# A change to a kernel

A Trainium2 kernel in Tile. Each change is traced through the code before it is run; then its result is given, and at the end why.

## The inputs

From the reference program:

~~~python
D_MODEL = 1024
BATCH = 1
SEQ = 512
DEPTH = 1
EPS = 1e-6
POOL_WINDOWS = (2, 4, 8, 16)
POOL_GROUPS = 4
POOL_WIDTH = D_MODEL // 2
POOL_GROUP_DIM = POOL_WIDTH // POOL_GROUPS
DN_HEADS = 8
DN_HEAD_DIM = 128
DN_WIDTH = DN_HEADS * DN_HEAD_DIM
CONV_WIDTH = 4
CHUNK = 64
PEER_HEADS = 8
N_KEYS = 128
N_EXPERTS = N_KEYS * N_KEYS
PEER_TOPK = 16
PEER_HALF = 128
PEER_QUERY_DIM = 2 * PEER_HALF
PEER_BLOCK = 64
SPLIT_POINTS = (
    POOL_WIDTH,
    POOL_WIDTH + 3 * DN_WIDTH,
    POOL_WIDTH + 4 * DN_WIDTH,
    POOL_WIDTH + 4 * DN_WIDTH + DN_HEADS,
    POOL_WIDTH + 4 * DN_WIDTH + 2 * DN_HEADS,
    POOL_WIDTH + 4 * DN_WIDTH + 2 * DN_HEADS + D_MODEL,
)
IN_COLS = POOL_WIDTH + 4 * DN_WIDTH + 2 * DN_HEADS + 2 * D_MODEL
SSD_HEADS = 16
SSD_HEAD_DIM = 64
SSD_INNER = SSD_HEADS * SSD_HEAD_DIM
SSD_GROUPS = 2
SSD_STATE = 128
SSD_CONV = 4
SSD_SCAN_CHUNK = CHUNK
CONV_DIM = SSD_INNER + 2 * SSD_GROUPS * SSD_STATE
SB_HEADS = 16
SB_HEAD_DIM = 64
SB_BLOCK = 128
def setup_inputs(seed=0):
    out = dict(first_inputs(seed))
    for name, value in second_inputs(seed + 1).items():
        if name != "x":
            out[name + "_2"] = value
    return out
def setup_inputs(seed=0):
    import zlib
    import numpy as np
    out = dict(_drawn_inputs(seed))
    spreads = {}
    factors = {'b_gate_2': 8.0, 'conv_b_2': 3.309}
    for name, (base, spread) in spreads.items():
        noise = np.random.default_rng([zlib.crc32(name.encode()), seed]).standard_normal(out[name].shape)
        drawn = base * np.exp(spread * noise) if base else spread * noise
        out[name] = __import__('jax').numpy.asarray(drawn.astype(out[name].dtype))
    for name, factor in factors.items():
        out[name] = (out[name] * factor).astype(out[name].dtype)
    return out
~~~

## The kernel

This version passes the check below. Parts that the changes do not touch are left out, as marked.

~~~python
from collections import deque
from contextlib import ExitStack
from itertools import zip_longest
import numpy as np
import concourse.bass as bass
import concourse.tile as tile
from concourse import mybir
F32 = mybir.dt.float32
F32R = mybir.dt.float32r
F16 = mybir.dt.float16
BF = mybir.dt.bfloat16
I32 = mybir.dt.int32
U32 = mybir.dt.uint32
AF = mybir.ActivationFunctionType
OP = mybir.AluOpType
AX = mybir.AxisListType
PSUM = bass.MemoryType.PSUM
# ... lines 18 to 20 left out
S, D = 512, 1024
NT = 4
# ... lines 23 to 32 left out
class Engine:
    def __init__(self, k, i, eng, per_elem):
        self.k, self.i, self.eng, self.per_elem, self.last = k, i, eng, per_elem, []
    def __getattr__(self, name):
        f = getattr(self.eng, name)
        if name == "dma_start" or not callable(f):
            return f
        def call(*args, **kw):
# ... lines 41 to 43 left out
            named = [(i == 0 and "out" not in kw, v) for i, v in enumerate(args)]
            named += [(key in ("out", "accum_out"), v) for key, v in kw.items()]
            for out, ap in named:
# ... lines 47 to 49 left out
                if ap.name in self.last and not out:
                    chained = 0.125
                by, end = k.ready.get(ap.name, (None, 0.0))
                if by != self.i:
                    start = max(start, end)
                if out:
                    outs.append(ap.name)
            cost = 0.07 + 0.065 * ("accum_out" in kw) + chained + n * self.per_elem
            self.last = outs
            k.done[self.i] = end = max(k.done[self.i], k.t, start) + cost
            for name in outs:
                k.ready[name] = self.i, end + 0.1
            return f(*args, **kw)
        return call
class Core:
    def __init__(self, k, nc):
        self.nc = nc
        self.vector, self.scalar = Engine(k, 0, nc.vector, 0.00106), Engine(k, 1, nc.scalar, 0.0009)
    def __getattr__(self, name):
        return getattr(self.nc, name)
class K:
    def __init__(self, tc, ctx, a, plan=None):
        self.tc, self.ctx, self.a = tc, ctx, a
        self.done, self.ready, self.counting, self.forced = [0.0, 0.0], {}, True, False
        self.nc = Core(self, tc.nc)
        self.n = 0
        self.plan, self.rec, self.late_low = plan, [], None
# ... lines 77 to 85 stand in the diff
    def dump(self, name, ap):
        if name in self.a:
            self.nc.sync.dma_start(out=self.a[name], in_=ap)
    def spawn(self, gen, delay=0.0, slack=1.5):
        task = [gen, self.t + delay, slack]
        self.bg.append(task)
        return task
    def when(self, t):
        while self.t < t and not self.forced:
            yield t - self.t
    def dve(self, lat=0.2):
        return self.when(self.done[0] + lat)
    def act(self, lat=0.2):
        return self.when(self.done[1] + lat)
    def step(self, task):
        try:
            d = next(task[0])
        except StopIteration:
            self.bg.remove(task)
            return False
        task[1] = max(task[1], self.t - task[2]) + d
        return True
    def pump(self):
        if self.nest:
            return
        self.nest = True
        for task in list(self.bg):
# ... lines 113 to 115 left out
    def drain(self, task):
        nested, self.nest = self.nest, True
        forced, self.forced = self.forced, self.forced or nested
        while task in self.bg:
            if task[1] > self.t and not nested:
                self.t = task[1]
                for o in list(self.bg):
                    if o is not task:
# ... lines 124 to 139 left out
    def tr(self, ps, src, ident):
        self.nc.tensor.transpose(ps, src, ident)
        self.t += 0.11
        self.ready[ps.name] = None, self.t + 0.2
    @staticmethod
    def all(steps):
        for _ in steps:
            pass
    def rsqrt(self, pool, out, v, tag):
        self.all(self.rsqrt_steps(pool, out, v, tag))
# ... lines 150 to 160 left out
    def normed(self, v, pairs, two):
# ... lines 162 to 166 left out
        for k, (dst, src) in enumerate(pairs):
            if two and k % 2:
                self.nc.scalar.activation(dst, src, AF.Copy, scale=rs[:, k:k + 1])
            else:
                self.nc.vector.tensor_scalar(dst, src, rs[:, k:k + 1], None, op0=OP.mult)
# ... lines 172 to 177 left out
    def split(self, src, hi, lo, scale=None):
        nc = self.nc
        if scale is None:
            nc.scalar.copy(hi, src)
            nc.vector.tensor_tensor(lo, src, hi.bitcast(F32), OP.subtract)
        else:
            nc.scalar.activation(hi, src, AF.Copy if isinstance(scale, float) else AF.Identity, scale=scale)
            nc.vector.scalar_tensor_tensor(out=lo, in0=src, scalar=scale, in1=hi.bitcast(F32),
                                           op0=OP.mult, op1=OP.subtract)
    def fetch(self, i):
        if self.plan is None or i in self.fetched or i >= len(self.plan) or not self.raws:
            return
        name, idx = self.plan[i]
        src = self.a[name][idx]
        raw = self.raws.popleft()
        if len(src.shape) == 3:
            src = src.rearrange("p c w -> p (c w)")
        self.nc.sync.dma_start(out=raw, in_=src)
        self.fetched[i] = raw
    def part(self, i):
        if i in self.parted:
            return
        self.parted.add(i)
        if self.plan is not None:
            if i < len(self.plan):
                self.emit_part(i)
            return
        self.done[1] = max(self.done[1], self.t) + 0.07 + 1024 * self.nc.scalar.per_elem
        if self.l_dve(i):
            self.done[0] = max(self.done[0], self.t, self.done[1] + 0.1) + 0.07 + 1024 * self.nc.vector.per_elem
    def emit_part(self, i):
# ... lines 209 to 215 stand in the diff
        self.nc.scalar.copy(h, raw)
        eng = self.nc.vector if self.l_dve(i) else self.nc.gpsimd
        low = lambda: eng.tensor_tensor(l, raw, h.bitcast(F32), OP.subtract)
        low() if self.late_low is None else self.late_low.append(low)
        self.parts[i] = (h, l)
        self.fetched[i] = None
        if self.more or any(raw is r for r in self.raw2):
            self.raws.append(raw)
    def ahead(self, part=True):
        if part:
            self.part(self.cur + 1)
        if self.plan is not None:
            for k in range(self.cur + 2, self.cur + 8):
                self.fetch(k)
    def slab(self, name, *idx):
        i = self.cur
        self.cur += 1
        self.rec.append((name, idx))
        assert self.plan is None or self.plan[i] == (name, idx)
        self.part(i)
        if self.plan is None:
            self.plan, self.counting = self.rec, False
            self.emit_part(i)
            self.plan, self.counting = None, True
        h, l = self.parts.pop(i)
        src = self.a[name][idx]
        if len(src.shape) == 3:
            c = src.shape[1]
            return h.rearrange("p (c w) -> p c w", c=c), l.rearrange("p (c w) -> p c w", c=c)
        return h, l
    def mm3(self, ps, terms, mid=None):
# ... lines 247 to 256 left out
    def proj_feat(self, name, idxs, act, consume, bufs=2, mid=None):
# ... lines 258 to 261 left out
        if self.pending:
# ... lines 263 to 265 left out
            pss = [self.pmm.tile([128, 512], F32, name=self.nm("pf"), tag=tag[0], bufs=tag[1]) for _ in first]
            lag = (2, lag)
            tok = lambda x, half: x.rearrange("p (n t) -> p n t", n=NT)[:, half[0]:half[1] + 1:half[1] - half[0], :]
            for s in range(16 + lag[1]):
                if s == max(lag[1] - 4, 1):
                    hl.append(self.slab(name, first[1]))
                    self.cur -= 1
                if s == 10 and self.spare:
                    self.part(self.cur + 1)
                if s == 8:
                    self.all(self.prep.pop(0))
                if s < 16:
                    feat(s % 8, halves[s // 8])
                for jj in range(2):
                    k = s - lag[jj]
                    if 0 <= k < 16:
                        h, l = hl[jj]
                        c, half = k % 8, halves[k // 8]
                        for n, (x, y) in enumerate(((l, ah), (h, al), (h, ah))):
                            self.mm(tok(pss[jj], half), x[:, c, :], tok(y[:, c, :], half), start=(k == 0 and n == 0),
                                    stop=(k == 15 and n == 2), skip_group_check=True)
                    if k == 15:
                        self.ahead()
                        self.cur += 1 - jj
                        consume(jj, pss[jj])
                if s and self.prep and next(self.prep[0], self) is self:
                    self.prep.pop(0) if s > 8 else None
            while self.prep:
                self.all(self.prep.pop(0))
        for i in idxs:
            h, l = self.slab(name, i)
            kc, w = h.shape[1], h.shape[2]
            for jj in range(w // 128):
                ps = self.pmm.tile([128, 512], F32, name=self.nm("pf"), tag="mm", bufs=bufs)
# ... lines 300 to 305 left out
    def proj_tok(self, name, i, act, consume, tag=("mm", 2), last=False):
        ah, al = act
        per = 1 if last else 2
        pst = [self.pmm.tile([128, per, 256], F32, name=self.nm("pt"), tag=tag[0], bufs=tag[1])
               for _ in range(NT // per)]
        hl = {}
        order = [(hf, t) for hf in range(2) for t in range(NT)]
        if last:
            order.insert(6, order.pop(3))
        for hf, t in order:
            if hf not in hl:
                hl[hf] = self.slab(name, i, hf)
                if last and hf:
                    self.cur -= 1
            h, l = hl[hf]
            sl = slice(t * 128, t * 128 + 128)
            for c in range(4):
                lh, ll = ah[:, 4 * hf + c, sl], al[:, 4 * hf + c, sl]
                for n, (x, y) in enumerate(((ll, h), (lh, l), (lh, h))):
                    self.mm(pst[t // per][:, t % per, :], x, y[:, c, :],
                            start=(hf == 0 and c == 0 and n == 0 and t % per == 0),
                            stop=(hf == 1 and c == 3 and n == 2 and t % per == per - 1),
                            skip_group_check=True)
            self.pump()
            if t == NT - 1:
                self.ahead(not last or hf == 0)
                if last and hf == 0:
                    self.cur += 1
            if hf == 1 and t % per == per - 1:
# ... lines 335 to 346 stand in the diff
        self.nc.vector.scalar_tensor_tensor(out=dst, in0=dst, scalar=1.0, in1=ps, op0=OP.add, op1=OP.mult)
    def softplus(self, pool, out, x, tag):
        nc = self.nc
        shp = list(x.shape)
        def T():
            return pool.tile(shp, F32, name=self.nm("sp"), tag=tag + str(T.k), bufs=1)
        T.k = 0
        ab = T(); T.k = 1
        e = T(); T.k = 2
        s = T(); T.k = 3
        s2 = T(); T.k = 4
        q = T()
        nc.scalar.activation(ab, x, AF.Abs)
        nc.scalar.activation(e, ab, AF.Exp, scale=-1.0)
        nc.vector.tensor_scalar(s, e, 2.0, None, op0=OP.add)
        nc.vector.reciprocal(s, s)
        nc.vector.tensor_tensor(s, s, e, OP.mult)
        nc.vector.tensor_tensor(s2, s, s, OP.mult)
        nc.vector.tensor_scalar(q, s2, 2.0 / 15, 2.0 / 13, op0=OP.mult, op1=OP.add)
        for k in (11, 9, 7, 5, 3, 1):
            nc.vector.tensor_tensor(q, q, s2, OP.mult)
            nc.vector.tensor_scalar(q, q, 2.0 / k, None, op0=OP.add)
        nc.vector.tensor_tensor(q, q, s, OP.mult)
        nc.vector.scalar_tensor_tensor(out=out, in0=x, scalar=0.0, in1=q, op0=OP.max, op1=OP.add)
    def consts(self):
        nc, a = self.nc, self.a
        self.ctx.enter_context(self.tc.manual_schedule())
        cp = self.ctx.enter_context(self.tc.tile_pool(name="consts", bufs=1))
        self.cp = cp
        self.ident = cp.tile([128, 128], F32, name="ident")
        self.vec = cp.tile([128, V_N], F32, name="vec")
        self.wp = self.ctx.enter_context(self.tc.tile_pool(name="weights", bufs=1))
# ... lines 379 to 382 left out
        self.big = self.ctx.enter_context(self.tc.tile_pool(name="big", bufs=1))
    def more_consts(self):
# ... lines 385 to 396 left out
        nc.vector.tensor_copy(self.identb, self.ident)
        yield
        self.pick = cp.tile([128, 16], F32R, name="pick")
        nc.vector.tensor_tensor(self.pick, self.ident[:, 0:16], self.ident[:, 32:48], OP.add)
        self.fold = cp.tile([128, 16], F32, name="fold")
        nc.vector.tensor_tensor(self.fold, self.ident[:, 0:16], self.ident[:, 16:32], OP.add)
# ... lines 403 to 409 left out
    def block1(self):
        with self.tc.tile_pool(name="block1sm", bufs=1) as self.sm:
            self.block1_()
    def block1_(self):
        nc, a, tc = self.nc, self.a, self.tc
        vec = self.vec
        with ExitStack() as ctx:
            big = self.big
            self.pmm = ctx.enter_context(tc.tile_pool(name="b1ps", bufs=1, space=PSUM))
# ... lines 419 to 425 left out
            def norm(t0):
                for t in (t0, t0 + 1):
                    nc.sync.dma_start(out=x_t[:, t, :], in_=a["x"][t * 128:(t + 1) * 128, :])
                    if t == 0:
                        nc.sync.dma_start(out=self.ident, in_=a["c_ident"])
# ... lines 431 to 440 left out
            def narrow_cols():
# ... lines 442 to 445 left out
                self.split(ws, whl[:, :, 0:16], whl[:, :, 16:32])
# ... lines 447 to 453 left out
            self.late_low = []
            self.part(0)
            self.prep = [second, self.more_consts(), narrow_cols()]
            self.all(first)
            for low in self.late_low:
                low()
            self.late_low = None
# ... lines 461 to 465 left out
            def ba():
                pba = self.pmm.tile([128, NT, 16], F32, name="pba", tag="sc", bufs=4)
# ... lines 468 to 482 left out
            def gate_b(i):
# ... lines 484 to 489 left out
                def put_g(j, ps):
                    nc.scalar.activation(sg, ps, AF.Tanh, scale=0.5)
# ... lines 492 to 502 left out
            for i in range(8):
                gate_b(i)
                if i % 2:
                    self.split(zs[:, i // 2, :], of0[:, 0, i // 2, :], of0[:, 1, i // 2, :])
            self.drain(bg1)
            of1 = big_tile("of1", F32R, "F").rearrange("p (k h) t -> p k h t", k=2)
            for h in range(4):
                self.split(zs[:, 4 + h, :], of1[:, 0, h, :], of1[:, 1, h, :])
# ... lines 511 to 514 left out
            for i in range(8):
                def put_y(j, ps, i=i):
# ... lines 517 to 519 left out
                    self.split(merged[:, i, :], mh[:, i, :], ml[:, i, :], 0.5)
# ... lines 521 to 526 left out
            def put_h(i):
                def f(t, ps):
# ... lines 529 to 540 left out
                    elif i == 3 and t == 2:
                        self.part(self.cur + 1)
                        self.all(self.prep[0])
                return f
            for i in range(4):
                self.proj_tok("w_mix_t", i, (mh, ml), put_h(i), tag=(("mm", 2), ("sc", 4))[i % 2], last=(i == 3))
            self.dump("d_h", h_out)
            self.h, self.hn = h_out, hn
    def narrow(self, xn, whl, out, bufs):
        xnh, xnl = xn
        ps = self.pmm.tile([128, 512], F32, name=self.nm("pn"), tag="sc", bufs=bufs)
# ... lines 552 to 559 left out
    def decay_rates(self, pba, narrow):
# ... lines 561 to 564 left out
        nc.scalar.activation(beta, pba[:, :, 0:8], AF.Exp, scale=-1.0)
# ... lines 566 to 582 left out
        pg = self.pmm.tile([128, 2, NT * H1], F32, name="pg", tag="sc", bufs=4)
# ... lines 584 to 586 left out
        nc.scalar.activation(ng, pg[:, 0, :], AF.Copy, scale=-1.0)
# ... lines 588 to 599 left out
    def conv(self, f, ps, base, nf, out, bias=None):
        nc, vec = self.nc, self.vec
        self.convs = [task for task in self.convs if task in self.bg]
        while len(self.convs) > (1 if len(out.shape) == 2 else 3):
            self.drain(self.convs.pop(0))
        cw = lambda j: vec[:, base + j * nf + f:base + j * nf + f + 1]
        y = self.wk.tile([128, 512], F32, name=self.nm("cy"), tag="cy", bufs=5)
        nc.scalar.activation(y, ps, AF.Identity, scale=cw(3), **({} if bias is None else dict(bias=bias)))
# ... lines 608 to 613 left out
        def silu():
            yield from self.dve(0.1)
            nc.scalar.activation(out, y, AF.Tanh, scale=0.5)
# ... lines 617 to 620 left out
    def pool_in(self, xn):
# ... lines 622 to 627 left out
        def pool(gi, xa):
# ... lines 629 to 648 left out
            py = self.pmm.tile([128, 512], F32, name=self.nm("py"), tag="tp", bufs=2)
            self.mm(py, pw[:, gi, :], p, start=True, stop=True)
            self.split(py, yh[:, gi, :], yl[:, gi, :], vec[:, V_PS + gi:V_PS + gi + 1])
# ... lines 652 to 657 left out
    def pool_up(self, xn, merged, blocks):
        nc, wk = self.nc, self.wk
        yh, yl = self.yhl
        for i in blocks:
            sg = wk.tile([128, 528], F32, name=self.nm("sga"), tag="sg", bufs=4)[:, :512]
            def put_g(j, ps, sg=sg):
                nc.scalar.activation(sg, ps, AF.Tanh, scale=0.5)
# ... lines 665 to 671 left out
            for k, sgk in ((i - 1, sg0), (i, sg)):
                ps = self.pmm.tile([128, 512], F32, name=self.nm("pf"), tag="mm", bufs=2)
# ... lines 674 to 689 left out
    def delta_qk(self, gi, g, xn, first, bg):
# ... lines 691 to 695 left out
        def late(hh, j, silu):
            yield from silu
            pk = self.pmm.tile([128, NT, 128], F32, name=self.nm("pk"), tag="tp", bufs=2)
            for n in range(NT):
                self.tr(pk[:, n, :], qk[:, hh, n, j, :], self.ident)
# ... lines 701 to 736 left out
    def delta_v(self, gi, g, xn):
# ... lines 738 to 740 left out
        def late(hh, vt, silu):
# ... lines 742 to 744 left out
            pv = self.pmm.tile([128, NT, 128], F32, name=self.nm("pv"), tag="tp", bufs=2)
            for n in range(NT):
                self.tr(pv[:, n, :], vt[:, n * 128:(n + 1) * 128], self.ident)
# ... lines 748 to 754 left out
    def delta_bg(self, gi, g, zs):
# ... lines 756 to 764 left out
        for hh in range(HG):
            h = h0 + hh
            pd = self.pmm.tile([128, NT, 128], F32, name=self.nm("pd"), tag="sc", bufs=4)
# ... lines 768 to 774 left out
        for hh in range(HG):
            DT = DTs[hh]
            for n2 in range(2):
                pp = self.pmm.tile([128, 2, 2, 128], F32, name=self.nm("pp"), tag="sc", bufs=4)
# ... lines 779 to 830 left out
        pz = self.pmm.tile([128, NU, 32], F32, name=self.nm("pz"), tag="sc", bufs=4)
        pz2 = self.pmm.tile([128, NU, 32], F32, name=self.nm("pz"), tag="sc", bufs=4)
# ... lines 833 to 840 left out
        pz = self.pmm.tile([128, NU, 32], F32, name=self.nm("pz"), tag="sc", bufs=4)
        pz2 = self.pmm.tile([128, NU, 32], F32, name=self.nm("pz"), tag="sc", bufs=4)
# ... lines 843 to 847 left out
        nc.scalar.activation(Uu[0:32, :, 32:64], pz[0:32], AF.Copy, scale=-1.0)
        nc.scalar.activation(Uu[64:96, :, 96:128], pz2[64:96], AF.Copy, scale=-1.0)
# ... lines 850 to 852 left out
        for u8 in range(2):
            us = slice(8 * u8, 8 * u8 + 8)
            pt = self.pmm.tile([64, 8, 64], F32, name=self.nm("pt64"), tag="sc", bufs=4)
            for u in range(8):
                self.tr(pt[:, u, :], Uu[0:64, 8 * u8 + u, 0:64], self.ident[0:64, 0:64])
# ... lines 858 to 860 left out
        for u8 in range(2):
            us = slice(8 * u8, 8 * u8 + 8)
            pz = self.pmm.tile([128, 8, 64], F32, name=self.nm("pz64"), tag="sc", bufs=4)
# ... lines 864 to 870 left out
        for u8 in range(2):
            us = slice(8 * u8, 8 * u8 + 8)
            pz = self.pmm.tile([64, 8, 64], F32, name=self.nm("pw64"), tag="sc", bufs=4)
# ... lines 874 to 878 left out
            nc.scalar.activation(Uu[0:64, us, 64:128], pz, AF.Copy, scale=-1.0)
# ... lines 880 to 885 left out
        for n in range(NT):
            bank = lambda s, n=n: self.pmm.tile([128, HG, 128], F32, name=self.nm(s), tag="sc", bufs=4)
# ... lines 888 to 953 left out
        for hh in range(HG):
            yield from self.when(made[hh])
            ps = self.pmm.tile([128, 512], F32, name=self.nm("tpo"), tag="sc", bufs=4)
            for t in range(NT):
                self.tr(ps[:, t * 128:(t + 1) * 128], vs[:, t, hh, :], self.ident)
# ... lines 959 to 961 left out
    def peer(self):
        with self.tc.tile_pool(name="peersm", bufs=1) as self.sm:
            self.peer_()
    def peer_(self):
        nc, a, tc, sm, big = self.nc, self.a, self.tc, self.sm, self.big
        h = self.h
        NE = 128
        ND = S - 128
        with ExitStack() as ctx:
# ... lines 971 to 973 left out
            Ad = dr.tile([NE // 4, 128, 4, ND], F32, name="Ad")
            pmain = ctx.enter_context(tc.tile_pool(name="pps", bufs=1, space=PSUM))
            self.pmm = pmain
# ... lines 977 to 979 left out
            wf = big.tile([128, D], F32, name="wf", tag="A")
            nc.sync.dma_start(out=wf, in_=a["brow"][:, B_FFN:B_FFN + D].to_broadcast([128, D]))
# ... lines 982 to 989 left out
            hnh = big.tile([128, 8, 512], F32R, name="hnh", tag="F")
            hnl = big.tile([128, 8, 512], F32R, name="hnl", tag="G")
            self.pending = self.feat(hn, hnh, hnl, lambda c: self.vec[:, V_FFN + c:V_FFN + c + 1],
# ... lines 993 to 1031 left out
            def put_q(j, ps):
                if j == 0:
                    nc.vector.tensor_tensor(hn[:, 0, :], hn[:, 0, :], wf, OP.mult)
# ... lines 1035 to 1038 left out
                if j % 2 == 0:
                    k = (j // 2) % 6
                    pair = qh[:, k] if k < 4 else wk.tile([128, 2, 512], F32, name=self.nm("q"), tag="o12", bufs=2)
                    qs.extend((pair[:, 0], pair[:, 1]))
                nc.scalar.copy(qs[j], ps)
                made.append(self.done[1] + 0.2)
            self.l_dve = lambda i: False
            sel = self.spawn(selects())
            self.proj_feat("w_q_t", range(16), (hnh, hnl), put_q)
            def chain():
                while sel in self.bg:
                    yield 1.0
                self.l_dve = lambda i: True
# ... lines 1052 to 1055 left out
            def down(i):
                wh, wl = self.slab("down_t", i)
                ps = pmain.tile([128, 512], F32, name=self.nm("pa"), tag="mm", bufs=2)
                self.mm3(ps[:, :ND], [(wh[:, c, :], wl[:, c, :], hnh[:, c, 128:], hnl[:, c, 128:])
# ... lines 1060 to 1072 left out
            while routing in self.bg and n0 <= NE - 4:
# ... lines 1074 to 1077 left out
            ar = big.tile([128, 2, 4, ND], F32, name="ar", tag="D")
            gr = big.tile([128, 2, ND // 32, 4, 32], F32, name="gr", tag="H")
            def load_g(dst, ib):
                nc.sync.dma_start(out=dst, in_=Gd[:, :, 4 * ib:4 * ib + 4, :].rearrange("b j i t -> j b i t"))
            def load_s(ib):
                if 4 * ib < n0:
                    nc.sync.dma_start(out=ar[:, ib % 2], in_=Ad[ib])
                    load_g(gr[:, ib % 2], ib)
            def weigh(act, g):
                b4 = lambda t_: t_.rearrange("p n (b t) -> p b n t", t=32)
                w = wk.tile([128, 2, ND], F32, name=self.nm("wr"), tag="pr", bufs=1)
                whl = wk.tile([128, 2, 2, ND], F32R, name=self.nm("whl"), tag="st", bufs=2)
                nc.vector.tensor_tensor(b4(w), b4(act), g, OP.mult)
                nc.scalar.copy(whl[:, 0], w)
                nc.vector.tensor_tensor(whl[:, 1], w, whl[:, 0].bitcast(F32), OP.subtract)
                return [(whl[:, 0, k], whl[:, 1, k]) for k in range(2)]
            self.nup = 0
            def up(*items, then=None):
                hl = [self.slab("up_t", i) for i, _ in items]
                n = len(items)
                for t in range(3):
                    sl = slice(t * 128, t * 128 + 128)
                    for j, (_, (wh, wl)) in enumerate(items):
                        uh, ul = hl[j]
                        for k, (l, r) in enumerate(((wh, uh), (wh, ul), (wl, uh))):
                            for f in range(2):
                                self.mm(ys[t][:, f, :], l[:, sl], r[:, f * 512:(f + 1) * 512],
# ... lines 1105 to 1111 stand in the diff
                if self.nup == NE - 11:
# ... lines 1113 to 1123 stand in the diff
                if n0 < NE:
                    stage(load)
                else:
                    load()
                ib += 1
            ctx2.close()
            py = ctx.enter_context(tc.tile_pool(name="pps2", bufs=1, space=PSUM))
            ys = [py.tile([128, 2, 512], F32, name=f"y{t}") for t in range(1, NT)]
            self.pace = (NE * 18 * 512 / 2400 - self.pace2) / (256 - self.ngather)
            def pair(i):
                r = weigh(ar[:, (i // 4) % 2, i % 4:i % 4 + 2, :], gr[:, (i // 4) % 2, :, i % 4:i % 4 + 2, :])
                if i % 4 == 2:
# ... lines 1136 to 1166 stand in the diff
        for src, tmp, vo, io in rows:
            nc.vector.max(out=vo[:, 0:8], in_=src)
        for src, tmp, vo, io in rows:
            nc.vector.max_index(out=io[:, 0:8], in_max=vo[:, 0:8], in_values=src)
        for src, tmp, vo, io in rows:
            nc.vector.match_replace(out=tmp, in_to_replace=vo[:, 0:8], in_values=src, imm_value=-3e38)
        for src, tmp, vo, io in rows:
            nc.vector.max(out=vo[:, 8:16], in_=tmp)
        for src, tmp, vo, io in rows:
            nc.vector.max_index(out=io[:, 8:16], in_max=vo[:, 8:16], in_values=tmp)
    def route(self, t, hs=slice(0, H1)):
        nc, wk = self.nc, self.wk
        W = lambda n, shp, dt=F32, b=1: wk.tile(shp, dt, name=self.nm(n), tag=n, bufs=b)
        nh = hs.stop - hs.start
        v, ix = self.rv[:, t, :, hs], self.rix[:, t, :, hs]
        cand = W("cand", [128, H1, NCAND])[:, hs]
        x, y = v[:, 0], v[:, 1]
        for a0, n, nb in ((0, 1, 16), (1, 2, 8), (3, 2, 4), (5, 3, 2), (8, 8, 1)):
            sh4 = [128, nh, n, nb]
            o = STARTS[a0]
            nc.vector.tensor_tensor(cand[:, :, o:o + n * nb].rearrange("p h (a b) -> p h a b", b=nb),
                                    x[:, :, a0:a0 + n, None].to_broadcast(sh4), y[:, :, None, 0:nb].to_broadcast(sh4), OP.add)
        z = self.ixz[:, hs]
        for f in range(2):
            nc.vector.tensor_copy(z[:, :, f, 1:], ix[:, f, :, :, None].to_broadcast([128, nh, 16, 2]))
        dz = W("dz", [128, H1, 2, 16, 2], F16)[:, hs]
        flat = lambda t_: t_.rearrange("p h f k j -> p (h f) (k j)")
# ... lines 1194 to 1216 left out
        for f, src in enumerate((pos, pb)):
            nc.vector.tensor_copy(pf[:, :, f, :], src.rearrange("p h (k j) -> p (h k) j", j=2))
# ... lines 1219 to 1250 left out
    def gates(self, t, Gd):
# ... lines 1252 to 1255 left out
        ps = self.ptp.tile([128, 4, 128], F32, name=self.nm("pt3"), tag="tp", bufs=2)
        self.tr(ps[:, 0, :], i12[:, 0], self.ident)
        self.tr(ps[:, 1, :], i12[:, 1], self.ident)
        self.tr(ps[:, 2, :], gate.rearrange("p h k -> p (h k)"), self.ident)
        TI, TG = (W(n, [128, 64, 2, 2], F16) for n in ("TI", "TG"))
        part = lambda t_: t_.rearrange("p k (a b) -> p k a b", b=2)
        nc.scalar.copy(TI.rearrange("p a k b -> p k a b"), part(ps[:, 0:2]))
        hi, lo = TG[:, :, 0], TG[:, :, 1]
        g = ps[:, 2].rearrange("p (a b) -> p a b", b=2)
        nc.scalar.activation(hi, g, AF.Copy, scale=GS)
        yield 2.0
        nc.vector.scalar_tensor_tensor(out=lo, in0=g, scalar=GS, in1=hi, op0=OP.mult, op1=OP.subtract)
        def finish(b, s, stg, oh, o1):
# ... lines 1269 to 1272 left out
            nc.scalar.activation(stg[:, :, 8 * s:8 * s + 8].rearrange("p i t -> p t i"), ps, AF.Copy, scale=1 / GS)
# ... lines 1274 to 1278 left out
        for b in range(4):
            stg = self.big.tile([128, 128, 32], F32, name=self.nm("stg"), tag="DH"[b % 2])
            for s in range(4):
# ... lines 1282 to 1290 left out
                yield from self.when(begin + self.gpace)
    def gather(self, hn):
# ... lines 1293 to 1307 left out
        def fetch():
            nonlocal nf
            while (nf < len(items) and items[nf][1] < done[items[nf][0]] + 4
                   and items[nf][1] < 16 * self.routed):
                kind, s = items[nf]
                nc.gpsimd.indirect_dma_start(
                    out=(ru, rv)[kind][:, s % 4, :], out_offset=None, in_=a[("down", "up")[kind]],
# ... lines 1315 to 1318 left out
        for n, (kind, s) in enumerate(items):
# ... lines 1320 to 1332 left out
            yield self.pace
# ... lines 1334 to 1341 left out
    def decay_rows(self, gr, gw, nh, bufs):
        nc = self.nc
        ps = self.pmm.tile([128, 512], F32, name=self.nm("pgr"), tag="sc", bufs=bufs)
        for n in range(NT):
            self.mm(ps[0:32 + nh, n * 128:n * 128 + 128], gw[:, n, :], self.triu, start=True, stop=True)
        nc.scalar.copy(gr[0:32 + nh], ps[0:32 + nh])
        nc.vector.tensor_tensor(gr[32:32 + nh], ps[32:32 + nh], gr[32:32 + nh].bitcast(F32), OP.subtract)
    def decay(self, pd, gr, nh, col, nb, out):
        nc = self.nc
        self.mm(pd, self.identb, self.mnegb[:, None, :].to_broadcast([128, NT, 128]),
                start=True, stop=False, skip_group_check=True)
        self.mm(pd, self.pick[0:32 + nh, col:col + 1].to_broadcast([32 + nh, 128]),
                gr[0:32 + nh].rearrange("p (n i) -> p n i", n=NT), start=False, stop=True, skip_group_check=True)
        for n in range(NT):
            nc.scalar.activation(out[:, n, :], pd[:, n, :], AF.Exp, bias=nb[:, n, col:col + 1])
    def block2(self):
        with self.tc.tile_pool(name="block2sm", bufs=1) as self.sm:
            self.block2_()
    def block2_(self):
        nc, a, tc, sm, big = self.nc, self.a, self.tc, self.sm, self.big
        vec = self.vec
        B8 = lambda n, tag, dt=F32: big.tile([128, 8, 512], dt, name=n, tag=tag)
        TK = lambda n, tag, dt=F32: big.tile([128, NT, D], dt, name=n, tag=tag)
        with ExitStack() as ctx:
            wk = self.wk = ctx.enter_context(tc.tile_pool(name="swk", bufs=1))
            self.pmm = ctx.enter_context(tc.tile_pool(name="sps", bufs=1, space=PSUM))
            ws = wk.tile([128, 8, 16], F32, name="ws2", tag="ws")
            nc.sync.dma_start(out=ws, in_=a["w_dt2"])
            xn = x2h, x2l = B8("x2h", "F", F32R), B8("x2l", "G", F32R)
            self.pending = self.feat(self.xs, x2h, x2l, lambda c: vec[:, V_NPRE + c:V_NPRE + c + 1]), ((1, 2), (0, 3)), 6, ("sc", 2)
            self.x2 = self.h
            self.spawn(self.block_input())
            self.wdt = wk.tile([128, 8, 32], F32R, name="ws2hl", tag="wshl")
# ... lines 1375 to 1381 stand in the diff
                yield from silu
                pt = self.pmm.tile([128, NT, 128], F32, name=self.nm("ptb"), tag="tp", bufs=2)
                for n in range(NT):
                    self.tr(pt[:, n, :], src[:, n * 128:(n + 1) * 128], self.ident)
                copy(dst, pt)
            def put_bc(j, ps):
                if j == 1:
                    self.split(ws, self.wdt[:, :, 0:16], self.wdt[:, :, 16:32])
                silu = self.conv(8 + j, ps, V_CW2, 12, self.bc[:, j, :], bias=vec[:, V_CB2 + 8 + j:V_CB2 + 9 + j])
                if j < 2:
                    silu = turn(self.bc[:, j, :], self.bt[:, j], nc.scalar.copy, silu)
                self.convs.append(self.spawn(silu))
            self.proj_feat("w_in2_t", range(8, 12), xn, put_bc)
            self.scan_rates(xn)
            xt = TK("xt", "C")
            def put_xs(f, ps):
                nonlocal late
                y = wk.tile([128, 512], F32, name=self.nm("xsf"), tag="cy", bufs=5)
                silu = self.conv(f, ps, V_CW2, 12, y, bias=vec[:, V_CB2 + f:V_CB2 + f + 1])
                late = self.spawn(turn(y, xt[:, :, f * 128:(f + 1) * 128], nc.vector.tensor_copy, silu))
                self.convs.append(late)
            self.proj_feat("w_in2_t", range(0, 8), xn, put_xs)
            scan = self.spawn(self.scan(xt, yt, late))
            for i in range(4):
                self.proj_tok("w_z2_t", i, xn,
                              lambda t, ps, i=i: self.silu2(zt[:, t:t + 2, i * 256:i * 256 + 256], ps),
                              tag=("mm" if i else "sd", 2))
# ... lines 1409 to 1424 left out
        with ExitStack() as ctx:
            wk = self.wk = ctx.enter_context(tc.tile_pool(name="bwk", bufs=1))
            self.pmm = ctx.enter_context(tc.tile_pool(name="bps", bufs=1, space=PSUM))
# ... lines 1428 to 1431 left out
            nc.vector.tensor_tensor(self.trilr, self.trilr.bitcast(F32), self.ident, OP.subtract)
# ... lines 1433 to 1438 left out
            def qk_slab(f, which, mid):
                def put(j, ps):
                    scale = (0.125, 1.0)[which]
# ... lines 1442 to 1444 left out
                    for s_ in range(2):
                        nc.scalar.activation(hl[s_][half[s_]], ps[half[s_]], AF.Copy, scale=scale)
                        if which:
                            nc.scalar.dma_start(out=hl[s_][half[1 - s_]].bitcast(F32), in_=hl[s_][half[s_]].bitcast(F32))
                    def rest():
                        for s_ in range(2):
                            nc.vector.scalar_tensor_tensor(out=lo[half[s_]], in0=ps[half[s_]], scalar=scale,
# ... lines 1452 to 1498 left out
            for i in range(8):
                if i >= NG:
                    sgs.append(self.gate2(xn, 44 + i, 8 + i))
                def put_y(j, ps, i=i):
# ... lines 1503 to 1505 left out
                    self.split(merged[:, i, :], mh[:, i, :], ml[:, i, :], 0.5)
                self.proj_feat("w_sb_t", [i], (oh, ol), put_y)
        with ExitStack() as ctx:
            wk = self.wk = ctx.enter_context(tc.tile_pool(name="cwk", bufs=1))
            self.pmm = ctx.enter_context(tc.tile_pool(name="cps", bufs=1, space=PSUM))
# ... lines 1511 to 1524 left out
            def finish(t, vector):
                if vector:
                    nc.vector.scalar_tensor_tensor(out=out[:, t], in0=out[:, t], scalar=scales[t], in1=x2[:, t],
                                                   op0=OP.mult, op1=OP.add)
                else:
                    nc.scalar.activation(out[:, t], out[:, t], AF.Copy, scale=scales[t])
                    nc.gpsimd.tensor_tensor(out[:, t], out[:, t], x2[:, t], OP.add)
                nc.sync.dma_start(out=a["out"][t * 128:(t + 1) * 128, :], in_=out[:, t, :])
            def finish_after(t):
                if t == 1:
                    self.all(norms(0, 2))
                    for k in range(2):
                        finish(k, True)
                elif t == 2:
                    self.all(norms(2, 1))
                    finish(2, True)
                elif t == 3:
                    self.all(norms(3, 1))
                    finish(3, True)
            def put_o(i):
                def f(t, ps):
                    sl = slice(i * 256, i * 256 + 256)
                    n = 1 if i == 3 else 2
                    for k in range(n):
                        nc.scalar.activation(junk, ps[:, k, :], AF.Square, accum_out=ss[:, t + k, i:i + 1])
                    nc.vector.tensor_tensor(out[:, t:t + n, sl], ps, wpost[:, None, sl].to_broadcast([128, n, 256]),
                                            OP.mult)
                    if i == 3:
                        finish_after(t)
# ... lines 1554 to 1561 stand in the diff
            self.nc.vector.scalar_tensor_tensor(out=self.xs[:, t, :], in0=v, scalar=1.0, in1=v, op0=OP.mult, op1=OP.mult,
                                                accum_out=acc)
        else:
            self.nc.scalar.activation(self.xs[:, t, :], v, AF.Square, accum_out=acc)
    def last_norms(self):
        self.square(1, 3)
        yield
        yield
        yield from self.norm_pair(0, 3)
    def norm_pair(self, t, u):
        nc = self.nc
        ss, v1 = self.ss2[:, :, t:u + 1:u - t], self.v1[:, t:u + 1:u - t]
        v = self.cp.tile([128, 2], F32, name=self.nm("me"), tag="me2", bufs=2)
        nc.vector.tensor_scalar(v1, ss[:, 0], 1.0 / D, EPS, op0=OP.mult, op1=OP.add)
        nc.vector.tensor_scalar(v, ss[:, 1], 1.0 / D, None, op0=OP.mult)
        nc.vector.scalar_tensor_tensor(out=v, in0=v1, scalar=EPS, in1=v, op0=OP.mult, op1=OP.add)
        yield from self.normed(v, [(self.xs[:, k, :], self.hw[:, k, :]) for k in (t, u)], t == 1)
    def block_input(self):
        r1 = self.sm.tile([128, NT], F32, name="r1")
        yield 14.0
        self.rsqrt(self.sm, r1, self.v1, "rt4")
        for t in range(NT):
            self.nc.vector.tensor_scalar(self.h[:, t, :], self.hw[:, t, :], r1[:, t:t + 1], None, op0=OP.mult)
            yield 2.0
    def scan_rates(self, xn):
        nc, a, sm, wk = self.nc, self.a, self.sm, self.wk
        pdt = self.pmm.tile([128, NT, 16], F32, name="pdt", tag="sc", bufs=2)
        narrow = self.narrow(xn, self.wdt, pdt, 2)
# ... lines 1590 to 1592 left out
        def rates():
# ... lines 1594 to 1610 left out
            pg = self.pmm.tile([128, 2, NT * 16], F32, name="pg2", tag="sc", bufs=2)
            self.mm(pg[:, 0, :], self.triu, ad, start=True, stop=True)
            self.mm(pg[:, 1, :], self.ones, ad, start=True, stop=True)
            nc.scalar.activation(r["ncs"], pg[:, 0, :], AF.Copy, scale=-1.0)
# ... lines 1615 to 1621 left out
    def scan(self, xt, yt, late):
# ... lines 1623 to 1627 left out
        for g in range(2):
            pc = self.pmm.tile([128, NT, 128], F32, name=self.nm("pcb"), tag="sc", bufs=2)
# ... lines 1630 to 1635 left out
        def across(n):
            for g in range(2):
# ... lines 1638 to 1646 left out
                if n:
                    py = self.pmm.tile([128, 8, 64], F32, name=self.nm("pyo"), tag="sc", bufs=2)
# ... lines 1649 to 1652 left out
        def update(n):
            for g in range(2):
                b8 = lambda t_: t_[:, n, 8 * g:8 * g + 8, None].to_broadcast([128, 8, 64])
                pS = self.pmm.tile([128, 8, 64], F32, name=self.nm("pS2"), tag="sc", bufs=2)
# ... lines 1657 to 1663 left out
        def weights(h):
            pd = self.pmm.tile([128, NT, 128], F32, name=self.nm("pd2"), tag="tp", bufs=2)
            DT = DTs[h] = wk.tile([128, NT, 128], F32, name=self.nm("DT2"), tag="DT", bufs=3)
            self.decay(pd, r["gr"], 16, h, r["ncs"], DT)
        def within(h):
            DT = DTs.pop(h)
# ... lines 1670 to 1673 left out
        def apply(h, DT):
            py = self.pmm.tile([128, NT, 64], F32, name=self.nm("pyd"), tag="sd", bufs=2)
# ... lines 1676 to 1721 left out
    def gate2(self, xn, slab, col, mid=None, fn=AF.Tanh):
        sg = self.wk.tile([128, 512], F32, name=self.nm("sg2"), tag="sg", bufs=4)
        self.proj_feat("w_in2_t", [slab], xn, lambda j, ps: self.nc.scalar.activation(
            sg, ps, fn, scale=0.5, bias=self.hbg[:, col:col + 1]), mid=mid)
        return sg
    def stick(self, s_, vt, og, oh, ol):
# ... lines 1728 to 1732 left out
        for f in range(8):
            q, (k, kl) = self.qk[f, 0][0][s_], self.qk[f, 1]
            k = k[s_]
            ps = self.pmm.tile([128, 3, 512], F32, name=self.nm("psb"), tag=f"sb{s_}", bufs=1)
# ... lines 1737 to 1752 left out
            for p in parts:
# ... lines 1754 to 1756 left out
                if p is parts[0]:
                    yield
            yield
            for t_ in (hi, lo):
                for kb in range(NT):
                    c, n = seg[kb]
                    for kk in range(kb, NT):
                        cc, nn = seg[kk]
                        self.mm(ps[:, c + n - nn:c + n], self.trilr if kk == kb else self.nonesr, t_[:, cc:cc + nn],
                                start=False, stop=(kk == NT - 1 and t_ is lo), skip_group_check=True)
# ... lines 1767 to 1776 left out
            if s_:
                nc.scalar.activation(oh[:, f, :], og[:, f, :], AF.Copy, scale=0.5)
# ... lines 1779 to 1792 left out
def layout(inp):
# ... lines 1794 to 1813 left out
    o["up"] = g["peer_up"][0]
    o["down_t"] = np.ascontiguousarray(o["down"].reshape(128, 128, 8, 128).transpose(0, 3, 2, 1))
    o["up_t"] = o["up"].reshape(128, 128, 1024)
# ... lines 1817 to 1876 left out
~~~

## The check

Each version is built for the chip and then run in the instruction-level simulator with its race detector on. The run must end, and the outputs must be finite and agree with the reference within bounds. A version can fail by a data race, a semaphore race, a deadlock, NaN or inf, wrong values, a read of memory that it has not written, or a refusal by the build. The simulator fills memory that was never written with NaN and refuses most reads of bytes that still belong to an earlier tile. Tile gives a tile its slot at its first write; tiles of one tag take their slots in the order in which the code first writes them, while other ready work may be reordered; a deadlock over slots is found when the kernel is built.

## Change 1, to the kernel above

~~~diff
--- before.py
+++ after.py
@@ -77,9 +77,9 @@
         self.fetched, self.parts, self.parted, self.cur = {}, {}, set(), 0
         self.t, self.bg, self.nest = 0.0, [], False
         self.pending, self.prep, self.convs = None, [], []
-        self.pace, self.pace2, self.gpace = 4.2, 1.0, 4.0
+        self.pace, self.pace2, self.gpace = 4.2, 17.0, 4.0
         self.rpace, self.space, self.routed = 3.4, 2.2, 0
-        self.l_dve, self.spare = (lambda i: True), None
+        self.l_dve, self.spare = (lambda i: True), []
     def nm(self, s):
         self.n += 1
         return f"{s}_{self.n}"
@@ -209,7 +209,7 @@
         self.fetch(i)
         raw = self.fetched[i]
         if self.spare:
-            (h, l), self.spare = self.spare, None
+            h, l = self.spare.pop(0)
         else:
             h = self.wp.tile([128, 1024], F32R, name=self.nm("wh"), tag="wh", bufs=2)
             l = self.wp.tile([128, 1024], F32R, name=self.nm("wl"), tag="wl", bufs=2)
@@ -335,12 +335,16 @@
                 consume(t + 1 - per, pst[t // per])
     def feat(self, src, dh, dl, scale, pool=None):
         def chunk(c, tiles=range(NT)):
-            ps = (pool or self.pmm).tile([128, 512], F32, name=self.nm("tp"), tag="tp", bufs=2)
-            for t in tiles:
-                self.tr(ps[:, t * 128:(t + 1) * 128], src[:, t, c * 128:(c + 1) * 128], self.ident)
+            n = len(tiles)
+            if c * n % NT == 0:
+                self.tps = (pool or self.pmm).tile([128, NT, 128], F32, name=self.nm("tp"), tag="tp", bufs=2)
+            o = c * n % NT
+            ps = self.tps[:, o:o + n]
+            for j, t in enumerate(tiles):
+                self.tr(ps[:, j], src[:, t, c * 128:(c + 1) * 128], self.ident)
             step = tiles[1] - tiles[0]
             ts = lambda x: x.rearrange("p (n t) -> p n t", n=NT)[:, tiles[0]:tiles[-1] + 1:step, :]
-            self.split(ts(ps), ts(dh[:, c, :]), ts(dl[:, c, :]), scale(c))
+            self.split(ps, ts(dh[:, c, :]), ts(dl[:, c, :]), scale(c))
         return chunk
     def silu2(self, dst, ps):
         self.nc.scalar.activation(dst, ps, AF.Tanh, scale=0.5)
@@ -1105,7 +1109,7 @@
                                         start=(self.nup == 0 and k == 0), stop=(self.nup + j == NE - 1 and k == 2))
                         self.pump()
                         if t == 2 and j < n - 1:
-                            self.part(self.cur + 1)
+                            then(t, j)
                     if then:
                         then(t)
                 self.nup += n
@@ -1113,11 +1117,10 @@
                     self.more = False
                     self.raws = deque(r for r in self.raws if any(r is b for b in self.raw2))
                 self.ahead()
-                if self.nup == NE - 3:
+                if self.nup == NE - 4:
                     assert not any(r is x for r in self.fetched.values() for x in xraw + hraw)
                     self.wf = xraw[0]
                     nc.sync.dma_start(out=self.wf, in_=a["brow"][:, B_FIN:B_FIN + D].to_broadcast([128, D]))
-                    self.l_dve = lambda i: False
             ib = 0
             while n0 < NE or ib < 2:
                 load = (lambda: load_s(ib)) if ib < 2 else None
@@ -1136,31 +1139,43 @@
                     load_s(i // 4 + 2)
                 return [(i + k, r[k]) for k in range(2)]
             pend = pair(0)
-            for i in range(0, NE - 2, 2):
+            for i in range(0, NE - 4, 2):
                 two, pend = pend, pair(i + 2)
                 up(two[0])
-                if i == NE - 4:
-                    self.spare = [hnh[:, 2 * k:2 * k + 2, :].rearrange("p c t -> p (c t)") for k in range(2)]
-                    self.part(self.cur + 2)
+                if i == NE - 6:
+                    self.spare = [[hnh[:, 4 * j + 2 * k:4 * j + 2 * k + 2, :].rearrange("p c t -> p (c t)")
+                                   for k in range(2)] for j in range(2)]
+                    self.part(self.cur + 3)
                 up(two[1])
-            self.part(self.cur + 2)
+            self.part(self.cur + 3)
+            last = pend + pair(NE - 2)
             self.drain(gather[0])
             self.hw = big.tile([128, NT, D], F32, name="hw", tag="D")
             self.xs = big.tile([128, NT, D], F32, name="xs", tag="A")
-            self.weigh_tile(0, nc.gpsimd)
+            self.weigh_tile(0)
             self.square(0, 0)
-            def add(t):
+            def add(t, j=None):
+                if j == 0:
+                    self.late_low = []
+                    self.part(self.cur)
+                    self.all(self.norm_pair(1, 2))
+                    for low in self.late_low:
+                        low()
+                    self.late_low = None
+                elif j == 1:
+                    self.part(self.cur + 1)
+                if j is not None:
+                    return
                 h2 = h[:, t + 1, :].rearrange("p (f d) -> p f d", f=2)
                 nc.vector.tensor_tensor(h2, h2, ys[t], OP.add)
-                self.weigh_tile(t + 1, nc.gpsimd if t == 2 else nc.vector)
+                self.weigh_tile(t + 1)
                 self.square(0, t + 1)
                 if t < 2:
                     self.square(1, t + 1)
                 else:
                     self.square(1, 0)
-                    self.all(self.norm_pair(1, 2))
                     self.prep = [self.last_norms()]
-            up(*pend, then=add)
+            up(*last, then=add)
             self.dump("d_hy", h)
     def top16(self, *rows):
         nc = self.nc
@@ -1375,7 +1390,7 @@
             self.bc = wk.tile([128, 4, 512], F32, name="bc", tag="bc")
             self.bt = wk.tile([128, 2, NT, 128], F32, name="bt", tag="bt")
             third = big.tile([128, 2, 1024], F32R, name="third", tag="C")
-            self.spare = third[:, 0], third[:, 1]
+            self.spare = [(third[:, 0], third[:, 1])]
             zt, yt, vt, og = TK("zt", "A"), TK("yt", "B"), TK("v2t", "H"), B8("og", "D")
             late = None
             def turn(src, dst, copy, silu):
@@ -1554,8 +1569,8 @@
                 return f
             for i in range(4):
                 self.proj_tok("w_out_t", i, (mh, ml), put_o(i), tag=(("mm", 2), ("sc", 4))[i % 2], last=(i == 3))
-    def weigh_tile(self, t, eng=None):
-        (eng or self.nc.vector).tensor_tensor(self.hw[:, t, :], self.h[:, t, :], self.wf, OP.mult)
+    def weigh_tile(self, t):
+        self.nc.vector.tensor_tensor(self.hw[:, t, :], self.h[:, t, :], self.wf, OP.mult)
     def square(self, k, t, vector=False):
         v, acc = (self.h, self.hw)[k][:, t, :], self.ss2[:, k, t:t + 1]
         if vector:
~~~

### Trace

1. The hunks, in diff order.
 - `__init__`: `pace2` 1.0 to 17.0 (pacing number); `spare` becomes a list.
 - `emit_part`: takes `self.spare.pop(0)` instead of the single pair.
 - `feat`: PSUM tag "tp", one [128,4,128] tile held in `self.tps`, shared by two half chunks; `split` source changes view.
 - `up`: `then(t, j)` replaces `self.part(self.cur + 1)` at t == 2, j < n-1.
 - `nup` test NE-3 to NE-4; `l_dve = False` removed.
 - Tail of the up loop: ends two experts earlier, two spares from hnh, parts at cur+3, last group of four.
 - `add(t, j)`: emits slab parts and `norm_pair(1, 2)` inside the t == 2 pass.
 - `block2`: spare wrapped in a list. `weigh_tile`: always VectorE.

2. `pace2` feeds `self.pace = (NE*18*512/2400 - self.pace2)/(256 - self.ngather)`. The numerator goes from 490.5 to 474.5. It only moves the emission points of the gather, which `self.drain(gather[0])` still finishes before `weigh_tile(0)`.

3. `feat`, full tiles: n=4, c*4%4=0 always, o=0, ps [128,4,128]. `ts(dh)` with step 1 over 0:4 is also [128,4,128]. Same 2 KiB bank as before.

4. `feat`, halves. For s=0, c=0, tiles (1,2): allocate, o=0, ps = tps[:,0:2]. For s=1, c=1: 2%4=2, no allocation, o=2, ps = tps[:,2:4]. s=8 has c=0 and allocates again; s=15 has c=7, o=2. Destination for (0,3) is slice 0:4:3, two tiles; the source is two tiles in order j=0,1, so tiles 0 and 3 match. Shapes agree.

5. Question: does PE now write the second half of a bank that ScalarE and VectorE still read for the first half? The Trainium skill's PSUM page says such a meeting raises a collision even on disjoint columns. Both accesses are to one tile, and Tile orders same-bank pairs of different engines within a tensor. The transposes never accumulate here, so cleared written-bits harm no sum.

6. Question: can two other "tp" tiles, live together, come between an even and an odd chunk, so that the second waits on `tps`? Between them the loop runs matmuls, and `next(self.prep[0], self)`; consumers come at k == 15, s >= 17, after the last `feat`. The printed prep items (norm work, `more_consts`, `narrow_cols`, `last_norms`) and `block_input` print no "tp" tile. Some of their lines are left out; nothing printed crosses.

7. Up tail, slab numbers written as expert numbers. `slab(i)` leaves cur=i+1, so `ahead` parts i+2. At i=122: after up(122), part 124 goes in the wh slot of 122. The spares are set and cur+3=126 takes spare 0 (hnh chunks 0:2, 2:4, each 1024 columns). After up(123), `ahead` parts 125, which takes spare 1 (4:6, 6:8). Then cur+3=127 takes the wh slot of 123. Four slabs live: 124 w0, 125 spare, 126 spare, 127 w1. They fit.

8. Raw buffers for those. At nup=117 `raws` shrinks to `raw2`; non-raw2 fetches reach at most 123. After up(122), fetch starts at cur+2=125, then 126. `part(126)` needs `fetched[126]`, so `raw2` must hold at least two; its definition is left out, and the name and the old tail fit two. Part 126 and part 125 return their raws, then 127 and 128 are fetched; part 127 returns one, which serves 129. The keys exist.

9. The nup test. nup runs 123, 124, then 128, so NE-4=124 is hit and 125 would not be. At 124 every slab up to 126 is parted, so no xraw or hraw remains in `fetched`. `self.wf` is filled before `weigh_tile(0)` reads it.

10. Are the new hnh chunks 4:8 still read? Their printed readers are the down projections and q projection, all emitted earlier; Tile orders the overwrite after them. If hraw overlaps hnh, its last slab, 123 at most, is already parted. `x2h` on tag F waits for the reads of 125 and 126, which come in the last group.

11. `weigh` slots: whl tag "st" has 2 bufs. `pend` (124) and `pair(126)` hold two; 122's has had its last read by up(123). w, tag "pr", is short-lived. `load_s(33)` is skipped since 132 < n0 fails. `hw` on tag D is written after the last read of `ar` in `pair(126)`. Accumulation flags: nup=124, j=3 gives 127 with stop at k=2.

12. `add` in t == 2. j=0: `part(128)` takes w0 after 124's last matmul. `norm_pair(1, 2)` reads ss2 and hw of tiles 1 and 2: those come from add(0) and add(1), both `square` calls included. Later junk squares write xs[:,3] and xs[:,0], not xs[:,1:3]. The deferred low of 128 runs before any refetch of its raw.

13. j=1: `part(129)` wants a wh/wl slot while w0 holds 128 and w1 holds 127, which j=3 has yet to read. Deadlock? The ScalarE copy into h129 waits for the j=3 matmuls. Those, and the j=2 matmuls ahead of them, read whl, written by `pair`, and the parts of 126 and 127 made before the group, and accumulate into ys. None sits behind that copy on ScalarE or behind low 129 on VectorE. PE proceeds, w1 is released, and the copy follows. `add(2)`, queued behind it, needs those matmuls anyway. No cycle.

14. The planning trace (plan None) emits at slab time: 123 pops spare 0, 124 spare 1, and 125, 126, 127 ask three wh tiles of two slots, all live together. That would lock if that trace were scheduled. The lines that run it are left out; whether it is discarded is not shown.

15. `block2`: first proj takes 128 and 129, and `s == 10 and self.spare` parts 130 into `third`; unpacking a tuple works. `l_dve` stays true, so lows are on VectorE, legal for SBUF float operands. `weigh_tile` on VectorE likewise, with wf and h written earlier.

16. No fault is certain. The riskiest new access is the write of h129 in step 13, closed by the j=3 matmuls depending on nothing behind it; the residual risk is the planning trace of step 14 and hidden "tp" users. The forecast is a pass.

Verdict before the run: it passes the check (chance of passing: 75 in 100).

### Result

The version deadlocked.

~~~text
DeadlockException: Deadlock detected!
Tile wh_1692_15390 (needed by I-15392, InstTensorCopy from kernel.py::43) is waiting for a slot of tag 'wh' of pool 'weights' (bufs=2); all of that tag's slots are held by wh_1688_15380, wh_1690_15385.
If the tiles on a line above must be live at the same time, raise bufs= for their tag or give some of them another tag.
  line 1889, in kernel: nc = program(arrays, {"out": (S, D)}, K.main)
  line 1882, in program: plan = emit(nc, tensors(nc, arrays, outs), run)
  line 1863, in emit: with tile.TileContext(nc) as tc:
~~~

## Trying a fix

Step 14 found this fault. Line 1882 is the planning `emit`, and it is scheduled at line 1863. wh_1692 is slab 127; wh_1688 and wh_1690 are slabs 125 and 126, filling bufs=2. Both spares must remain unused until slab 123 is read.

~~~diff
--- before.py
+++ after.py
@@ -1143,10 +1143,10 @@
                 two, pend = pend, pair(i + 2)
                 up(two[0])
-                if i == NE - 6:
-                    self.spare = [[hnh[:, 4 * j + 2 * k:4 * j + 2 * k + 2, :].rearrange("p c t -> p (c t)")
-                                   for k in range(2)] for j in range(2)]
-                    self.part(self.cur + 3)
                 up(two[1])
+            self.spare = [[hnh[:, 4 * j + 2 * k:4 * j + 2 * k + 2, :].rearrange("p c t -> p (c t)")
+                           for k in range(2)] for j in range(2)]
+            self.part(self.cur + 2)
             self.part(self.cur + 3)
+            self.ahead(False)
             last = pend + pair(NE - 2)
             self.drain(gather[0])
~~~

The planning trace now puts 124 and 125 in the spares and 126 and 127 in the two slots. The planned trace puts 124 and 125 in the slots and 126 and 127 in the spares, so 128 and 129 reuse slots whose readers come earlier. `ahead(False)` fetches 128 and 129 into the returned raws. The moved parts need no more buffers; what remains is a fault that the deadlock hid, such as one in the shared `tps` tile. Chance of passing: 82 in 100.

The patched version passed the check.

The pass confirms the slot count in both orders, and the patch cures the fault for the check; it was not run on a chip. "Both spares must remain unused until slab 123 is read" is too strong: the planning pass need only keep them from 123. That two raws hold 128 and 129 rests on left-out lines. Given up is parting 126 before `up(two[1])`. `ahead(False)` was not tested alone. `third` still goes by emission order.

## Why change 1 failed

With `plan` None, `slab` calls `emit_part` itself, so a list of spares serves whichever slabs are emitted next. `up` builds all of `hl` before its first matmul, and 125 is last read at t == 2, after the t == 0 matmuls that read 127: a cycle. Before the change the last group was two slabs; the one spare went to 125, and 126 and 127 fitted the slots.

On a chip. The build stops while the instructions are being ordered, so no program exists and nothing reaches a chip.

The trace in hindsight. Step 14 found the right pass, slabs and count, then set them aside as hanging on whether that pass is scheduled. Step 16 ranked this as residual risk and forecast a pass.

The printed code speaks against discarding it. `slab` deliberately runs `self.emit_part(i)` under `self.plan is None`, which allocates real tiles and issues the real copy and subtract, and the matmuls of `up` follow unchanged. The traceback shows the stop in `plan = emit(...)`, at the TileContext.

Step 7's "They fit" holds only for the planned order, where 126 and 125 take the spares; the failing version never reached that order. Following the t loop of `up` in step 14 would have closed the cycle. Step 15 likewise traced only the planned order: with `plan` None, slab 128 pops `third`, which the patched version leaves so, and it passes.

To carry over. When a kernel emits its slabs in two orders, a planning pass and a planned one, and a change enlarges a group or adds buffers taken in order of emission, count the live slots of the tag in both orders.
